# A change to a kernel

A Trainium2 kernel in Tile. Each change is traced through the code before it is run; then its result is given, and at the end why.

## The inputs

From the reference program:

~~~python
D_MODEL = 2048
BATCH = 1
SEQ = 512
DEPTH = 1
CTX_LEN = 256
GRID_W = 64
N_DIR = 2
D_MIX = D_MODEL
SSD_WIDTH = D_MIX // 2
GDN_WIDTH = D_MIX - SSD_WIDTH
SSD_HEAD_DIM = 64
SSD_HEADS = SSD_WIDTH // SSD_HEAD_DIM
SSD_GROUPS = 2
SSD_HEADS_PER_GROUP = SSD_HEADS // SSD_GROUPS
SSD_STATE = 128
SSD_CONV_DIM = SSD_WIDTH + 2 * SSD_GROUPS * SSD_STATE
GDN_HEAD_DIM = 128
GDN_HEADS = GDN_WIDTH // GDN_HEAD_DIM
GDN_CONV_DIM = 3 * GDN_WIDTH
CONV_K = 5
CHUNK = 128
EPS = 1e-6
OFF_XBC = D_MIX
OFF_DT = OFF_XBC + SSD_CONV_DIM
OFF_QKV = OFF_DT + N_DIR * SSD_HEADS
OFF_BETA = OFF_QKV + GDN_CONV_DIM
OFF_ALPHA = OFF_BETA + N_DIR * GDN_HEADS
IN_DIM = OFF_ALPHA + N_DIR * GDN_HEADS
DEPTH_2 = 2
N_MEM = 256
W_MEM = D_MODEL // 4
W_CONV = (D_MODEL - W_MEM) // 2
W_DIFF = D_MODEL - W_MEM - W_CONV
W_MIX = W_CONV + W_DIFF + W_MEM
CONV_GROUP_DIM = 128
CONV_GROUPS = W_CONV // CONV_GROUP_DIM
CONV_WIDTH = 3
DIFF_V_DIM = 128
DIFF_HALF_DIM = 64
MEM_HEAD_DIM = 128
def setup_inputs(seed=0):
    out = dict(first_inputs(seed))
    for name, value in second_inputs(seed + 1).items():
        if name != "x":
            out[name + "_2"] = value
    return out
def setup_inputs(seed=0):
    import zlib
    import numpy as np
    out = dict(_drawn_inputs(seed))
    spreads = {}
    factors = {'c_ctx': 3.634,
     'b_ada': 3.205,
     'conv_ssd_b': 5.177,
     'ssd_d': 3.224,
     'ssd_norm_w': 2.763,
     'gdn_norm_w': 4.775,
     'conv_b_2': 6.095,
     'diff_q_norm_g_2': 7.679,
     'diff_k_norm_g_2': 8.0,
     'lambda_k2_2': 5.373,
     'diff_head_norm_g_2': 7.5,
     'mem_norm_g_2': 8.0,
     'mem_q_norm_g_2': 8.0,
     'mem_k_norm_g_2': 8.0}
    for name, (base, spread) in spreads.items():
        noise = np.random.default_rng([zlib.crc32(name.encode()), seed]).standard_normal(out[name].shape)
        drawn = base * np.exp(spread * noise) if base else spread * noise
        out[name] = jnp.asarray(drawn.astype(out[name].dtype))
    for name, factor in factors.items():
        out[name] = (out[name] * factor).astype(out[name].dtype)
    return out
~~~

## The kernel

This version passes the check below. Parts that the changes do not touch are left out, as marked.

~~~python
import math
from functools import partial
from itertools import chain, zip_longest
from contextlib import ExitStack, contextmanager
import numpy as np
import concourse.bass as bass
import concourse.tile as tile
from concourse import mybir
F32 = mybir.dt.float32
F32R = mybir.dt.float32r
I32 = mybir.dt.int32
AF = mybir.ActivationFunctionType
ALU = mybir.AluOpType
AX = mybir.AxisListType
ADD, SUB, MUL, MAX, MIN = ALU.add, ALU.subtract, ALU.mult, ALU.max, ALU.min
P = 128
D = 2048
KT = 16
SEQ, CTX = 512, 256
EPS = 1e-6
GH = 8
AHEAD = {"ada": 200, "mem": 300, "A": 300, "z": 300, "S": 300, "C": 150, "o1": 300, "tm": 300, "fm": 300, "o2": 300}
ZFILL = {"keys": 2, "keys end": 2, "head": 1, "group": 2, "pair": (2, 2, 2, 4)}
# ... lines 24 to 30 stand in the diff
    m = {"ident": i == j, "LS": -1.0 * (i > j), "US": -1.0 * (i < j), "LI": i >= j, "UI": i <= j}
# ... lines 32 to 43 stand in the diff
    e2[np.arange(48), np.arange(48)] = 1.0
    e2[64 + np.arange(48), np.arange(48)] = 1.0
    sel = (np.arange(P)[:, None] % 32 == np.arange(2)[None, :]).astype(np.float32)
    return np.concatenate([cst, dist, e2, cut, sel], axis=1).astype(np.float32)
COLS = {}
_n = 0
for _name, _w in (
    ("pre", 16), ("post", 16), ("ssdn", 8), ("gdnn", 1), ("c", 16), ("cc", 16), ("bada", 48),
    ("dsk", 8), ("ng", 32), ("mng", 32), ("cw2", 36), ("cb2", 12),
    ("dqg", 2), ("dkg", 2), ("dhg", 2), ("mqg", 2), ("mkg", 2),
    ("csw", 60), ("csb", 12), ("cgw", 120),
):
# ... lines 56 to 58 left out
def lay_out(inp):
    a = {k: np.asarray(v) for k, v in inp.items()}
    def tiles(v):
        return v.reshape(-1, P).T
    def fm(w):
        n = w.shape[1] // P
        return np.ascontiguousarray(w.reshape(2, 8, P, n, P).transpose(3, 0, 2, 1, 4)).reshape(n, 2, P, 1024)
    def tm(w, g):
        n = w.shape[1] // g
        return np.ascontiguousarray(w.reshape(8, 2, P, n, g).transpose(3, 0, 2, 1, 4)).reshape(n, 8, P, 2 * g)
    o = {}
    o["xT"] = np.ascontiguousarray(a["x"][0].T).reshape(KT, P, SEQ)
    o["cT"] = np.ascontiguousarray(a["ctx"][0].T.reshape(8, 2, P, CTX).transpose(0, 2, 1, 3)).reshape(8, P, 512)
    o["mT"] = np.ascontiguousarray(a["mem_2"][0].T.reshape(8, 2, P, 256).transpose(0, 2, 1, 3)).reshape(8, P, 512)
    cw2 = a["conv_w_2"].reshape(2 * 3 * 6, P).T
    dup = lambda v: np.concatenate([v, v], axis=1).T
    cols = [
        tiles(a["pre_norm_w"]), tiles(a["post_norm_w"]), tiles(a["ssd_norm_w"]), tiles(a["gdn_norm_w"]),
        tiles(a["c"]), tiles(a["c_ctx"]), tiles(a["b_ada"]), tiles(np.repeat(a["ssd_d"][0], 64)), tiles(a["norm_g_2"]), tiles(a["mem_norm_g_2"]),
        cw2, tiles(a["conv_b_2"]), dup(a["diff_q_norm_g_2"]), dup(a["diff_k_norm_g_2"]),
        a["diff_head_norm_g_2"].T, a["mem_q_norm_g_2"].T, a["mem_k_norm_g_2"].T,
        tiles(a["conv_ssd_w"]), tiles(a["conv_ssd_b"]), tiles(a["conv_gdn_w"]),
    ]
    o["cols"] = np.ascontiguousarray(np.concatenate(cols, axis=1))
    db, gb = a["ssd_dt_bias"][0], a["gdn_dt_bias"][0]
    da, ga = a["ssd_a_log"][0], a["gdn_a_log"][0]
    o["rowp"] = np.concatenate(
        [db[0], gb[0], db[1], gb[1], da[0], ga[0], da[1], ga[1]]
        + [a[n][l] for l in range(2) for n in ("lambda_q1_2", "lambda_k1_2", "lambda_q2_2", "lambda_k2_2")]
    )[None, :].copy()
    w = a["w_in"][0]
    small = np.concatenate([w[:, 3584:3600], w[:, 6704:6712], w[:, 3600:3616], w[:, 6712:6720], w[:, 6688:6704]], axis=1)
    o["w_small"] = np.ascontiguousarray(small.reshape(2, 8, P, 64).transpose(0, 2, 1, 3)).reshape(2, P, 512)
    o["w_in"] = fm(np.concatenate([w[:, :3584], w[:, 3616:6688]], axis=1))
    o["w_out"] = fm(a["w_out"][0])
    wa = a["w_ada"][0].reshape(KT, P, 6, 1024)
    o["w_ada"] = np.ascontiguousarray(wa.transpose(2, 0, 1, 3))
    for l in range(2):
# ... lines 97 to 99 left out
        o[f"w_fm{l}"] = fm(np.concatenate([w[:, :3072], w[:, 5376:6144], w[:, 6656:]], axis=1))
        o[f"w_mkv{l}"] = tm(a["w_mem_kv_2"][l], 512)
        o[f"w_o{l}"] = fm(a["w_out_2"][l])
    o["cst"] = shape_constants()
    return o
class K:
    def __init__(self, tc, I, out):
        self.tc, self.nc, self.I, self.out = tc, tc.nc, I, out
        self.st, self.ld = tc.nc.scalar, tc.nc.sync
        self.queue = []
        self.part = "A"
# ... lines 111 to 125 left out
    def split(self, hi, lo, src, eng=None):
        nc = self.nc
        nc.scalar.copy(hi, src)
# ... lines 129 to 138 left out
    def proj_fm(self, outs, src, m=P, halves=(0, 1)):
        nc = self.nc
        for half in halves:
            hi, lo = self.wpiece(src[half], 8 * m)
            for ps, xh, xl in outs:
                for k in range(8):
                    kk = 8 * half + k
                    s = slice(k * m, (k + 1) * m)
# ... lines 147 to 149 left out
    def proj_tm(self, pss, src, g, xh, xl):
        nc = self.nc
        for pc in range(8):
            hi, lo = self.wpiece(src[pc], 2 * g)
            for t, ps in enumerate(pss):
                ts = slice(t * P, (t + 1) * P)
                for k in range(2):
                    kk = 2 * pc + k
                    s = slice(k * g, (k + 1) * g)
# ... lines 159 to 161 left out
    def psum(self, tag, name=None):
        return self.pp.tile([P, 512], F32, tag=tag, name=name or tag)
    def big(self, name, dt=F32):
        return self.xy.tile([P, 512], dt, tag="xy", name=name)
    def tmp(self, name, dt=F32):
        return self.wk.tile([P, 512], dt, tag="t", name=name)
    def small(self, shape, name):
        one = name in ("rx", "rt")
        return self.sm.tile(shape, F32, tag=f"{name}{int(np.prod(shape[1:]))}", name=name, bufs=1 if one else 2)
    def transposes(self, ps, src, n=4):
        for m in range(n):
            self.nc.tensor.transpose(ps[:, m * P:(m + 1) * P], src[:, m * P:(m + 1) * P], self.C["ident"])
    def rsqrt_small(self, out, src, scale, n):
        v, sh = self.nc.vector, list(out.shape)
        f = lambda t: t if len(sh) == 2 else t.rearrange("p (a b) -> p a b", a=sh[1])
        m = int(np.prod(sh[1:]))
        x, t = f(self.small([P, m], "rx")), f(self.small([P, m], "rt"))
        e = f(self.sm.tile([P, m], I32, tag=f"i{m}", name="ri", bufs=1))
        v.tensor_scalar(out=x, in0=src, scalar1=scale, scalar2=EPS, op0=MUL, op1=ADD)
# ... lines 181 to 190 left out
    def m4(self, name):
        return self.C[name].rearrange("p (o j) -> p o j", o=1).to_broadcast([P, 4, P])
    def first(self, out, src):
        with self.tc.high_priority(4000):
            self.nc.sync.dma_start(out=out, in_=src)
    def setup(self, ctx):
        nc, tc, I = self.nc, self.tc, self.I
        self.cp = ctx.enter_context(tc.tile_pool(name="cp", bufs=1))
        self.wst = ctx.enter_context(tc.tile_pool(name="wst", bufs=3))
        self.xy = ctx.enter_context(tc.tile_pool(name="xy", bufs=48))
        self.sm = ctx.enter_context(tc.tile_pool(name="sm1", bufs=4))
        self.dr = ctx.enter_context(tc.tile_pool(name="dr", bufs=1, space=bass.MemoryType.DRAM))
        self.cols = self.cp.tile([P, COLS["csw"]], F32, name="cols")
        self.first(self.cols, I["cols"][:, :COLS["csw"]])
        ident = self.cp.tile([P, P], F32, name="ident")
        self.first(ident, I["cst"][:, :P])
# ... lines 207 to 213 stand in the diff
        nc, I = self.nc, self.I
        nm = len(NCONST) * P
        def load(t, src):
            nc.sync.dma_start(out=t, in_=src)
            return t
# ... lines 219 to 227 stand in the diff
        nc.vector.tensor_scalar(out=self.negc, in0=self.negc, scalar1=-1.0, scalar2=None, op0=MUL)
        self.e2 = self.cp1.tile([P, 48], F32R, name="e2")
        nc.vector.tensor_copy(self.e2, load(self.tmp("e2r")[:, :48], I["cst"][:, nm + 896:nm + 944]))
        self.hcw = self.cp1.tile([P, 192], F32, name="hcw")
        cw = load(self.tmp("cw")[:, :192], I["cols"][:, COLS["csw"]:])
        nc.vector.tensor_scalar(out=self.hcw, in0=cw, scalar1=0.5, scalar2=None, op0=MUL)
        self.hcb = self.hcw[:, 60:72]
        lamv = load(self.tmp("lamr"), I["rowp"][:, 96:].to_broadcast([P, 512])).rearrange("p (a b d) -> p a b d", a=4, b=2)
        lm = self.wk.tile([P, 4, 64], F32, tag="t", name="lm")
        nc.vector.tensor_tensor(out=lm, in0=lamv[:, :, 0, :], in1=lamv[:, :, 1, :], op=MUL)
        ls = self.cp1.tile([P, 4], F32, name="ls")
        nc.vector.tensor_reduce(out=ls, in_=lm, axis=AX.X, op=ADD)
        le = self.cp1.tile([P, 4], F32, name="le")
        nc.scalar.activation(out=le, in_=ls, func=AF.Exp)
        self.nlam = self.cp.tile([P, 2], F32, name="nlam")
        self.lam_init = [0.8 - 0.6 * float(np.exp(-0.3 * l)) for l in range(2)]
# ... lines 244 to 249 left out
        ps = self.psum("g", "rsc")
# ... lines 251 to 258 left out
    def rstd_diag(self, sq, n, width, dg, cols=None):
# ... lines 260 to 263 left out
        for c in range(t):
            nc.vector.tensor_scalar(out=dg[:, c * P:(c + 1) * P], in0=self.C["ident"], scalar1=cols[:, c:c + 1], scalar2=None, op0=MUL)
        return dg
    def rstd_rows(self, dg, out):
        nc, n = self.nc, dg.shape[1]
        ps = self.psum("g", "rs")
        nc.tensor.matmul(ps[:, :n], lhsT=self.ones, rhs=dg, start=True, stop=True)
        nc.scalar.copy(out, ps[:, :n])
    def ada_setup(self):
# ... lines 273 to 277 left out
        th = self.cp1.tile([P, 32], F32, name="cth")
# ... lines 279 to 284 left out
        self.mod = self.cp1.tile([P, 32, 2], F32, name="mod")
        self.am = self.cp1.tile([P, KT, 2], F32, name="am")
    def ada_chunk(self, cch):
        nc = self.nc
        pss = [self.psum("ch", "ada") for _ in range(2)]
        for q in range(KT // 4):
            raws = []
            for k in range(4 * q, 4 * q + 4):
                with self.tc.high_priority(AHEAD["ada"]):
                    raw = self.wk.tile([P, 1024], F32, tag="ar", name="ar")
                    nc.sync.dma_start(out=raw, in_=self.I["w_ada"][cch, k])
# ... lines 296 to 307 left out
        for r, ps in zip(rows, pss):
            nc.scalar.copy(r, ps)
        yield
        tp = self.psum("g", "adat")
        for h in range(2):
            for t in range(4):
                c = 2 * (4 * h + t)
                nc.tensor.matmul(tp[:, c:c + 2], lhsT=rows[h][:, t * P:(t + 1) * P], rhs=self.sel32, start=True, stop=True)
        m = self.mod[:, cch * 8:(cch + 1) * 8, :]
        c0 = COLS["bada"] + cch * 8
        b = self.cols[:, c0:c0 + 8].rearrange("p (t o) -> p t o", o=1).to_broadcast([P, 8, 2])
        nc.vector.tensor_tensor(out=m, in0=tp[:, :16].rearrange("p (t s) -> p t s", s=2), in1=b, op=ADD)
    def gate_acc(self, i):
        nc = self.nc
        acc = self.wk.tile([P, 512], F32, tag="gacc", name="gacc")
        for k in range(KT):
            w = self.wk.tile([P, 512], F32, tag="gw", name="gw")
            nc.sync.dma_start(out=w, in_=self.I["w_ada"][4 + i // 2, k][:, (i % 2) * 512:(i % 2 + 1) * 512])
# ... lines 326 to 333 left out
        ps = self.psum("g", "gate")
# ... lines 335 to 339 left out
    def mem_prep(self):
        nc = self.nc
        self.mh, self.ml = [], []
        for t in range(8):
            x = self.tmp("mT")
            with self.tc.high_priority(AHEAD["mem"]):
                nc.sync.dma_start(out=x, in_=self.I["mT"][t])
# ... lines 347 to 359 left out
    def mem_proj(self, l, i, name):
        nc = self.nc
        pss = [self.psum("mm", name) for _ in range(2)]
        for pc in range(8):
            with self.tc.high_priority(AHEAD["mem"]):
# ... lines 365 to 367 left out
                nc.gpsimd.dma_start(out=raw, in_=self.I[f"w_mkv{l}"][i][pc])
                for k in range(2):
                    s, g = slice(k * 512, (k + 1) * 512), self.col("mng", l * 16 + 2 * pc + k)
                    nc.scalar.activation(out=hi[:, s], in_=raw[:, s], func=AF.Copy, scale=g)
                    nc.vector.scalar_tensor_tensor(out=lo[:, s], in0=raw[:, s], scalar=g, in1=hi[:, s].bitcast(F32), op0=MUL, op1=SUB)
            for t, ps in enumerate(pss):
                ts = slice(t * P, (t + 1) * P)
                for k in range(2):
                    kk, s = 2 * pc + k, slice(k * 512, (k + 1) * 512)
# ... lines 377 to 381 left out
    def mem_k(self, l):
# ... lines 383 to 386 left out
        for t in range(2):
            ss = self.small([P, 4], "mkss")
            for h in range(4):
                j = self.junk()
                nc.scalar.activation(out=j, in_=pss[t][:, h * P:(h + 1) * P], func=AF.Square,
                                     scale=self.mr[:, t:t + 1], accum_out=ss[:, h:h + 1])
# ... lines 393 to 396 left out
            nc.vector.tensor_tensor(out=kt.rearrange("p (h j) -> p h j", h=4), in0=pss[t].rearrange("p (h j) -> p h j", h=4),
                                    in1=r.rearrange("p (h o) -> p h o", o=1).to_broadcast([P, 4, P]), op=MUL)
# ... lines 399 to 409 left out
    def mem_v(self, l):
# ... lines 411 to 413 left out
        for t in range(2):
            e = self.tmp("mve")
            nc.scalar.activation(out=e, in_=pss[t], func=AF.Copy, scale=self.mr[:, t:t + 1])
            self.store(mvd[:, t, :], e)
    def junk(self):
        return self.wk.tile([P, P], F32, tag="junk", name="junk", bufs=2)
    def load_x(self):
# ... lines 421 to 423 left out
        for src, n, out, acc in (("cT", 8, self.cts, self.cacc), ("xT", 16, self.xts, self.xacc)):
            for t in range(n):
                big = src == "xT" and t < 15
                m = self.big("xT") if big else self.wk.tile([P, 512], F32, tag="xT2" if src == "xT" else "cT", name=src)
                nc.sync.dma_start(out=m, in_=self.I[src][t])
# ... lines 429 to 484 left out
        for half in range(2):
# ... lines 486 to 499 left out
    def tables(self, ph, ps):
# ... lines 501 to 511 left out
        T = lambda name, w=48: (self.ts if name in ("sp", "ncum", "dtd") else self.tb).tile([P, w, n], F32, tag=f"tab{name}{ph.name}", name=name)
# ... lines 513 to 532 left out
        sp = T("sp")
        nc.vector.scalar_tensor_tensor(out=sp, in0=x1, scalar=0.0, in1=pl, op0=MAX, op1=ADD)
        be = T("be", 16)
        nc.scalar.activation(out=be, in_=v[:, 48:64, :], func=AF.Tanh, scale=0.5)
        nc.vector.tensor_scalar(out=be, in0=be, scalar1=0.5, scalar2=0.5, op0=MUL, op1=ADD)
        G = W("G")
        negc = self.negc.rearrange("p (c o) -> p c o", o=1).to_broadcast([P, 48, n])
# ... lines 540 to 542 left out
        nc.tensor.matmul(cps[:, :24 * n], lhsT=self.C["UI"], rhs=Gf[:, :24 * n], start=True, stop=True)
        nc.tensor.matmul(cps[:, 24 * n:48 * n], lhsT=self.C["LI"], rhs=Gf[:, 24 * n:], start=True, stop=True)
# ... lines 545 to 549 left out
        ncum = T("ncum")
        nc.vector.tensor_scalar(out=ncum, in0=cum, scalar1=-1.0, scalar2=None, op0=MUL)
        dke = T("dke")
        nc.vector.tensor_tensor(out=dke, in0=tv, in1=cum, op=SUB)
        nc.scalar.activation(out=dke, in_=dke, func=AF.Exp)
        dec = T("dec")
# ... lines 556 to 558 left out
        nbe = T("nbe", 16)
# ... lines 560 to 562 left out
        dtd = T("dtd")
# ... lines 564 to 570 left out
        for c in range(n):
            nc.tensor.transpose(rps[:112, c * P:(c + 1) * P], cin[:, c, :], self.C["ident"])
        tok = ph.tok
        rh = self.tmp("rh", F32R)
        nc.scalar.copy(rh[:112, :tok], rps[:112, :tok])
        rows = (self.tb if ph.lat else self.ts).tile([P, tok], F32R, tag="tabrows" + ph.name, name="rows")
        nc.scalar.copy(rows[:64, :], rps[:64, :tok])
# ... lines 578 to 580 left out
    def row_bcast(self, out, ph, c, t0=0, n=None):
        n = n or ph.tok
        self.nc.tensor.matmul(out, lhsT=self.e2[:112, c:c + 1].to_broadcast([112, P]), rhs=ph.rows[:112, t0:t0 + n],
                              start=True, stop=True)
    def unit_rows(self, ph, u, d):
        ps = self.psum("g", "rows")
# ... lines 587 to 593 left out
    def ucol(self, ph, tab, c, u, bcast=True):
# ... lines 595 to 598 left out
        return v.rearrange("p (a o) -> p a o", o=1).to_broadcast([P, 4, P]) if bcast else v
    def conv_silu(self, ps, ph, widx, bidx, nt, out):
# ... lines 601 to 604 left out
        nc.scalar.copy(x, ps)
        bias = self.hcb[:, bidx:bidx + 1] if bidx is not None else 0.0
        nc.scalar.activation(out=acc, in_=ps, func=AF.Identity, scale=w(2), bias=bias)
# ... lines 608 to 617 left out
    def gdn_tile(self, which, h, phs, outs):
        t = which * 8 + h
        tg = self.targets(phs, "qkv")
        self.proj_fm(tg, self.I["w_in"][28 + t])
        for ph, (ps, _, _), out in zip(phs, tg, outs):
            self.conv_silu(ps, ph, 72 + t, None, 24, out)
    def unit_tile(self, name):
        return self.wk.tile([P, 512], F32, tag=f"in{name}", name=name)
# ... lines 626 to 633 left out
    def seg(self, ph, ps, c, u, name, cols=None):
        t = self.tmp(name)
        cols = self.ucol(ph, ph.ncum, c, u, False) if cols is None else cols
        for m in range(4):
            s = slice(m * P, (m + 1) * P)
            self.nc.scalar.activation(out=t[:, s], in_=ps[:, s], func=AF.Identity, bias=cols[:, m:m + 1])
        return t
    def stage_a(self, ph, u, kT):
        nc = self.nc
        v4 = lambda t: t.rearrange("p (m j) -> p m j", m=4)
# ... lines 644 to 646 left out
        for m in range(4):
            nc.scalar.activation(out=self.junk(), in_=tp[:, m * P:(m + 1) * P], func=AF.Square, accum_out=ss[:, m:m + 1])
# ... lines 649 to 651 left out
        nc.vector.tensor_tensor(out=v4(ktm), in0=v4(tp), in1=rk.rearrange("p (a o) -> p a o", o=1).to_broadcast([P, 4, P]), op=MUL)
        self.defer(lambda: self.stage_a2(ph, u, ktm))
    def stage_a2(self, ph, u, ktm):
        nc = self.nc
        v4 = lambda t: t.rearrange("p (m j) -> p m j", m=4)
# ... lines 657 to 659 left out
        nc.scalar.copy(kn, tp2)
# ... lines 661 to 663 left out
        R.A, R.Ad = self.diag_tile(f"A{ph.name}{u}")
# ... lines 665 to 672 left out
        for m in range(4):
            s = slice(m * P, (m + 1) * P)
            nc.tensor.matmul(kk[:, s], lhsT=kn[:, s], rhs=kn[:, s], start=True, stop=True)
        A = self.tmp("A")
        if ph.lat:
            nc.vector.tensor_tensor(out=A, in0=p1, in1=p2, op=MAX)
        else:
            nb = self.ucol(ph, ph.ncum, 40, u, False)
            for m in range(4):
                s = slice(m * P, (m + 1) * P)
                nc.vector.scalar_tensor_tensor(out=A[:, s], in0=rB[:, s], scalar=nb[:, m:m + 1], in1=p1[:, s], op0=ADD, op1=MAX)
        nc.scalar.activation(out=A, in_=A, func=AF.Exp, scale=-1.0)
# ... lines 685 to 689 left out
        nc.vector.tensor_tensor(out=A, in0=kk, in1=A, op=MUL)
        b1, b2 = self.tmp("b1"), self.tmp("b2")
        nc.gpsimd.tensor_tensor(out=v4(b1), in0=self.m4("LS"), in1=self.ucol(ph, ph.be, 0, u), op=MUL)
        nc.gpsimd.tensor_tensor(out=v4(b2), in0=self.m4("US"), in1=self.ucol(ph, ph.be, 8, u), op=MUL)
        nc.gpsimd.tensor_tensor(out=b1, in0=b1, in1=b2, op=ADD)
        nc.vector.tensor_tensor(out=A, in0=A, in1=b1, op=MUL)
        self.store(R.A, A)
        At = self.tmp("At")
        nc.vector.transpose(out=At, in_=A)
        self.store(At_dram, At)
    def diag_tile(self, name):
        t = self.dr.tile([1, 4 * (32 * 512 + 32)], F32, name=name)
        full = t[0, :P * 512].rearrange("(p w) -> p w", w=512)
        blocks = t.rearrange("o (b r) -> (o b) r", b=4)[:, :32 * 512].rearrange("b (i m j) -> b m i j", i=32, m=4)[:, :, :, :32]
        return full, blocks
    def solve(self, units):
        nc = self.nc
        M = self.sol.tile([P, 32, 32], F32, tag="solM", name="solM")
        T = self.sol.tile([P, 256], F32, tag="solT", name="solT")
# ... lines 709 to 715 left out
        for j in range(1, 31):
            r = 31 - j
            t = T[:, :r * j].rearrange("p (r c) -> p r c", c=j)
            nc.vector.tensor_tensor(out=t, in0=M[:, j + 1:, j:j + 1].to_broadcast([P, r, j]),
                                    in1=M[:, j:j + 1, 0:j].to_broadcast([P, r, j]), op=MUL)
# ... lines 721 to 729 left out
    def inverse(self, ph, u):
        nc = self.nc
        v4 = lambda t: t.rearrange("p (m j) -> p m j", m=4)
        R = ph.units[u]
        dx, l0 = R.dx
        xs = []
        for d in range(2):
            x = self.wk.tile([P, P], F32, tag=f"xd{d}", name=f"xd{d}")
            for b in range(4):
                r0 = 64 * d + l0 + 4 * b
                self.ld.dma_start(out=v4(x)[32 * b:32 * b + 32], in_=dx[r0:r0 + 4].rearrange("m (i j) -> i m j", i=32))
            xs.append(x)
        A = self.wk.tile([P, 512], F32, tag="ldA", name="ldA")
        self.ld.dma_start(out=A, in_=R.A)
        xf, xb = xs
        xt = self.wk.tile([P, P], F32, tag="xt", name="xt")
# ... lines 746 to 806 stand in the diff
        v4 = lambda t: t.rearrange("p (m j) -> p m j", m=4)
        R = ph.units[u]
        ms = [slice(m * P, (m + 1) * P) for m in range(4)]
        T = self.inverse(ph, u)
        self.flush()
        kn = self.wk.tile([P, 512], F32, tag="ldkn", name="ldkn")
        self.ld.dma_start(out=kn, in_=R.kn)
        ktm = self.wk.tile([P, 512], F32, tag="ldktm", name="ldktm")
        self.ld.dma_start(out=ktm, in_=R.ktm)
        ke, vb, at, qd = [], [], [], []
        for d in range(2):
            t = self.wk.tile([P, 512], F32, tag="ke", name="ke") if d == 0 else ktm
            nc.gpsimd.tensor_tensor(out=v4(t), in0=v4(ktm), in1=self.ucol(ph, ph.dke, 24 * d + 16, u), op=MUL)
# ... lines 820 to 822 left out
        for d in range(2):
            t = self.wk.tile([P, 512], F32, tag=f"vb{d}", name=f"vb{d}")
            nc.vector.tensor_tensor(out=v4(t), in0=v4(vp), in1=self.ucol(ph, ph.be, 8 * d, u), op=MUL)
            vb.append(t)
        if ph.lat:
# ... lines 828 to 830 left out
            for m in range(4):
                nc.scalar.activation(out=self.junk(), in_=qp[:, ms[m]], func=AF.Square, accum_out=ssq[:, m:m + 1])
# ... lines 833 to 837 left out
            for m in ms:
                nc.tensor.matmul(qk[:, m], lhsT=kn[:, m], rhs=qT[:, m], start=True, stop=True)
            nc.vector.tensor_tensor(out=DT, in0=qk, in1=DT, op=MUL)
            for d, mk in ((0, "UI"), (1, "LI")):
                t = self.wk.tile([P, 512], F32, tag="at", name="at") if d == 0 else DT
                nc.gpsimd.tensor_tensor(out=v4(t), in0=v4(DT), in1=self.m4(mk), op=MUL)
                at.append(t)
                rp = self.unit_rows(ph, u, d)
                e = self.tmp("eR")
                nc.scalar.activation(out=e, in_=rp, func=AF.Exp)
# ... lines 848 to 853 left out
        for i in range(ph.n):
            for hl, h in enumerate(heads):
                steps = []
                for d in range(2):
                    ch = i if d == 0 else ph.n - 1 - i
                    m = ch if ph.lat else 2 * hl + ch
                    steps.append(self.chunk(ph, d, h, ch, ms[m], i, T[d], kn, ke[d], vb[d], at, qd, po if ph.lat else None, done))
# ... lines 861 to 865 left out
        for m in range(4):
            nc.scalar.activation(out=self.junk(), in_=po[:, ms[m]], func=AF.Square, accum_out=sso[:, m:m + 1])
# ... lines 868 to 874 left out
        nc.vector.tensor_tensor(out=v4(o), in0=v4(po), in1=f.rearrange("p (a o) -> p a o", o=1).to_broadcast([P, 4, P]), op=MUL)
        self.defer(lambda: self.stage_c2(u, o))
    def stage_c2(self, u, o):
# ... lines 878 to 881 left out
        nc.scalar.activation(out=oT, in_=op, func=AF.Copy, scale=self.col("gdnn"))
        self.store(self.yd[8 + u], oT)
    def chunk(self, ph, d, h, ch, m, i, T, kn, ke, vb, at, qd, o, done):
        nc = self.nc
        if i == 0 and not ph.lat:
            self.S[d][h] = self.wk.tile([P, P], F32, tag="S", name="S")
        S = self.S[d][h]
        ps = self.psum("ch", f"ch")
        first = i == 0 and not ph.lat
        c = 24 * d + 16 + h
        if first:
            r = vb[:, m]
        else:
            nc.tensor.matmul(ps[:, 0:P], lhsT=kn[:, m], rhs=S, start=True, stop=True)
# ... lines 896 to 898 left out
        nc.tensor.matmul(ps[:, P:2 * P], lhsT=T[:, m], rhs=r, start=True, stop=True)
        vn = self.wk.tile([P, P], F32, tag=f"vn", name="vn")
        nc.scalar.copy(vn, ps[:, P:2 * P])
        if ph.lat:
            if not done:
                done.append(nc.tensor.matmul(o[:, m], lhsT=qd[d][:, m], rhs=S, start=True, stop=False).ins)
            else:
                with self.tc.issue_after(done[0]):
                    nc.tensor.matmul(o[:, m], lhsT=qd[d][:, m], rhs=S, start=False, stop=False)
        yield
        last = ph.lat and i == ph.n - 1
        if not last:
            nc.tensor.matmul(ps[:, 2 * P:3 * P], lhsT=ke[:, m], rhs=vn, start=True, stop=True)
            if first:
                nc.vector.tensor_copy(S, ps[:, 2 * P:3 * P])
            else:
                nc.vector.scalar_tensor_tensor(out=S, in0=S, scalar=ph.dec[:, c, ch:ch + 1], in1=ps[:, 2 * P:3 * P], op0=MUL, op1=ADD)
        if ph.lat:
            nc.tensor.matmul(o[:, m], lhsT=at[d][:, m], rhs=vn, start=False, stop=last and d == 1)
    def ssd_tile(self, t, phs, outs):
        tg = self.targets(phs, "xbc")
        self.proj_fm(tg, self.I["w_in"][16 + t])
        for ph, (ps, _, _), out in zip(phs, tg, outs):
            self.conv_silu(ps, ph, t, t, 12, out)
    def ssd_states(self, g, btm, xtm, hp):
# ... lines 924 to 926 left out
        for ph in (self.pc, self.pl):
            n = ph.n
            for i in range(n - 1 if ph.lat else n):
                for d in range(2):
                    ch = i if d == 0 else n - 1 - i
                    c0 = 24 * d + 8 * g
                    b8 = lambda tab: tab[:, c0:c0 + 8, ch:ch + 1].to_broadcast([P, 8, 64])
# ... lines 934 to 938 left out
                    if h[d] is None:
                        nc.scalar.copy(new, st)
# ... lines 941 to 948 left out
    def ssd_group(self, g):
        nc, wk = self.nc, self.wk
        pl, both = self.pl, (self.pl, self.pc)
        v4 = lambda t: t.rearrange("p (m j) -> p m j", m=4)
# ... lines 953 to 958 left out
        for ph in both:
# ... lines 960 to 962 left out
            nc.scalar.copy(b, tp[:, :ph.tok])
        cb = wk.tile([P, 512], F32, tag="cb", name="cb")
        def products():
            cbp = self.psum("g", "cbp")
            for c in range(4):
                s = slice(c * P, (c + 1) * P)
                nc.tensor.matmul(cbp[:, s], lhsT=bT["l"][:, s], rhs=cT[:, s], start=True, stop=True)
            nc.scalar.copy(cb, cbp)
        def x_tokens(t, xT):
            for ph in both:
                tp = self.psum("g", "xtp")
                self.transposes(tp, xT[ph.name], ph.n)
                nc.scalar.copy(xtm[ph.name][:, :, t * P:(t + 1) * P], tp[:, :ph.tok].rearrange("p (c j) -> p c j", c=ph.n))
# ... lines 976 to 989 left out
        for pr in range(4):
            yd = self.psum("ch", "yd")
            for e in range(2):
# ... lines 993 to 999 left out
                for m in range(4):
                    s = slice(m * P, (m + 1) * P)
# ... lines 1002 to 1005 left out
                nc.gpsimd.tensor_tensor(out=v4(b1), in0=self.m4("LI"), in1=self.scol(pl.sp, 24 + hc), op=MUL)
                for m in range(4):
                    s = slice(m * P, (m + 1) * P)
                    nc.vector.scalar_tensor_tensor(out=b1[:, s], in0=self.C["UI"], scalar=pl.sp[:, hc, m:m + 1],
# ... lines 1010 to 1019 left out
            for d in range(2):
# ... lines 1021 to 1025 left out
                rp = self.psum("g", "rp2")
                c0 = 24 * d + 8 * g + 2 * pr
                sel = self.wk.tile([112, 2, 64], F32R, tag="sel", name="sel")
                nc.vector.tensor_copy(sel, self.e2[:112, c0:c0 + 2].bitcast(F32).rearrange("p (a o) -> p a o", o=1).to_broadcast([112, 2, 64]))
                nc.tensor.matmul(rp, lhsT=sel.rearrange("p a j -> p (a j)"), rhs=pl.rows[:112, :], start=True, stop=True)
                eR = self.tmp("eR")
                nc.scalar.activation(out=eR, in_=rp, func=AF.Exp)
# ... lines 1033 to 1043 left out
    def ssd_rstd(self, g):
        sq = self.zp.tile([P, 512], F32, tag="t", name="sqr")
        self.ld.dma_start(out=sq, in_=self.rbd[g])
        dg = self.rstd_diag(sq, 512, 512, self.zp.tile([P, 512], F32, tag="t", name="rdiag"))
        def rest():
            rb = self.zp.tile([P, 512], F32, tag="t", name="rb")
# ... lines 1050 to 1052 left out
    def scol(self, tab, c):
        return tab[:, c, :].rearrange("p (a o) -> p a o", o=1).to_broadcast([P, 4, P])
    def z_tile(self, t):
        nc = self.nc
        tg = self.targets((self.pl,), "z")
        ps = tg[0][0]
        for half in range(2):
            part, self.part = self.part, "z"
            self.proj_fm(tg, self.I["w_in"][t], halves=(half,))
            self.part = part
            if half:
                th = self.zp.tile([P, 512], F32, tag="t", name="zth")
                nc.scalar.activation(out=th, in_=ps, func=AF.Tanh, scale=0.5)
# ... lines 1066 to 1068 left out
    def work(self, name, bufs):
        @contextmanager
        def scope():
            with self.tc.tile_pool(name=name, bufs=1) as p:
                old, self.wk = getattr(self, "wk", None), Work(p, bufs)
                yield
                self.wk = old
        return scope()
# ... lines 1077 to 1079 left out
    def block1(self):
# ... lines 1081 to 1085 left out
        with ExitStack() as st:
            self.cp1 = st.enter_context(tc.tile_pool(name="cp1", bufs=1))
            dram = lambda n, sh: self.dr.tile(sh, F32, name=n)
            self.zd, self.yd, self.rbd = dram("zd", [16, P, 512]), dram("yd", [16, P, 512]), dram("rbd", [2, P, 512])
            self.S = [[None] * GH for _ in range(2)]
# ... lines 1091 to 1098 left out
            with self.work("wk0", {"t": 3, "acc": 3, "rx": 1, "rc": 1, "ar": 9, "cT": 8, "xT2": 1}):
# ... lines 1100 to 1111 left out
            self.tb = st.enter_context(tc.tile_pool(name="tb", bufs=1))
            self.zp = Work(st.enter_context(tc.tile_pool(name="zp", bufs=1)), {"t": 3, "junk": 1})
            self.rest = chain(*(self.z_tile(t) for t in range(16)))
            sol = st.enter_context(ExitStack())
            self.sol = Work(sol.enter_context(tc.tile_pool(name="sol", bufs=1)), {})
            self.ts = sol.enter_context(tc.tile_pool(name="ts", bufs=1))
            with self.work("wkA", {"t": 10, "inkT": 2, "inkTc": 1, "junk": 2}):
                with self.work("wkT", {"t": 4, "s": 9}):
# ... lines 1120 to 1130 left out
                    if p == 2:
                        self.solve(pl.units[0:4])
                self.fill(ZFILL["keys end"])
                self.flush()
            self.solve(pc.units)
            self.part = "S"
            with self.work("wkS", {"t": 5, "hp": 9, "sel": 1, "bt": 2}):
                self.ssd_group(0)
                self.solve(pl.units[4:8])
                self.fill(ZFILL["group"])
                self.ssd_group(1)
                self.flush()
# ... lines 1143 to 1149 stand in the diff
                    for j in range(2):
                        u = 2 * p + j
                        qT = self.unit_tile("qT")
                        self.gdn_tile(0, u, (pl,), (qT,))
                        self.stage_c(pl, u, ls[j], qT)
                        if p == 3 and j == 0:
                            old, self.wk = self.wk, self.zp
                            self.yh, self.yl = self.y1(range(8))
                            self.wk = old
                    if p == 0:
                        self.ssd_rstd(1)
                    self.fill(ZFILL["pair"][p])
# ... lines 1162 to 1172 left out
    def sq_add(self, acc, src, first, eng=None):
        nc = self.nc
        if first:
# ... lines 1176 to 1208 left out
    def merge1(self):
        nc = self.nc
        self.part = "o1"
        with self.work("wkO", {"t": 5, "junk": 2, "acc": 2, "sql": 2, "rO": 1, "gacc": 4, "gw": 4}):
            ahead = [self.psum("mm", "o1") for _ in range(3)]
            for m, ps in enumerate(ahead):
                self.proj_fm([(ps, self.yh, self.yl)], self.I["w_out"][m], halves=(0,))
# ... lines 1216 to 1220 left out
            for m in range(16):
                ps = ahead[m] if m < 3 else self.psum("mm", "o1")
                self.proj_fm([(ps, yh, yl)], self.I["w_out"][m], halves=(1,) if m < 3 else (0, 1))
# ... lines 1224 to 1237 left out
            for k in range(16):
                xr = self.wk.tile([P, 512], F32, tag="xr", name="xr", bufs=4)
                nc.sync.dma_start(out=xr, in_=self.I["xT"][k])
# ... lines 1241 to 1245 left out
    def next_x(self, l, k, x, acc):
# ... lines 1247 to 1250 left out
        nc.scalar.activation(out=h, in_=x, func=AF.Copy, scale=g)
# ... lines 1252 to 1263 left out
    def head_norm(self, pss, nseg, w, out):
# ... lines 1265 to 1268 left out
        for t in range(4):
            nc.scalar.activation(out=out[t], in_=pss[t], func=AF.Copy, scale=self.rc2[:, t:t + 1])
            j = self.wk.tile([P, 512], F32, tag="t", name="hj")[:, :n]
            nc.scalar.activation(out=j, in_=out[t], func=AF.Square)
            nc.vector.tensor_reduce(out=ss[:, t * nseg:(t + 1) * nseg], in_=v(j), axis=AX.X, op=ADD)
        r = self.small([P, 4 * nseg], "hr")
        self.rsqrt_small(r, ss, 1.0 / w, 4 * nseg)
        for t in range(4):
            rb = r[:, t * nseg:(t + 1) * nseg].rearrange("p (s o) -> p s o", o=1).to_broadcast([P, nseg, w])
            nc.vector.tensor_tensor(out=v(out[t]), in0=v(out[t]), in1=rb, op=MUL)
    def qk_group(self, l, src, gain, name):
# ... lines 1280 to 1285 left out
        for h in range(3):
            ps = self.psum("g", "qkT")
            for t in range(4):
                nc.tensor.transpose(ps[:, t * P:(t + 1) * P], tmt[:, t, h * P:(h + 1) * P], self.C["ident"])
# ... lines 1290 to 1294 left out
            for c in range(2):
                r, o, lo = slice(64 * c, 64 * c + 64), slice(64 - 64 * c, 128 - 64 * c), los[c]
                if gain is None:
                    nc.scalar.copy(st[c][r], ps[r])
                    nc.vector.tensor_tensor(out=lo[r], in0=ps[r], in1=st[c][r].bitcast(F32), op=SUB)
                    nc.gpsimd.dma_start(out=st[c][o], in_=lo[r])
                else:
                    nc.scalar.activation(out=st[c][r], in_=ps[r], func=AF.Copy, scale=gain[r])
# ... lines 1303 to 1307 left out
    def v_group(self, src):
        pss = self.tm_group(src, 384)
        v = self.wk.tile([P, 4, 384], F32, tag="vtm", name="vtm")
        for t in range(4):
            self.nc.scalar.activation(out=v[:, t, :], in_=pss[t], func=AF.Copy, scale=self.rc2[:, t:t + 1])
        return v
    def keys_first(self, pt, n):
# ... lines 1315 to 1317 left out
        self.nc.scalar.copy(e[:, :n * P], tp[:, :n * P])
# ... lines 1319 to 1324 left out
    def diff_head(self, l, h, q, k, v, hl):
# ... lines 1326 to 1328 left out
        nm = len(NCONST) * P
        nc.sync.dma_start(out=bias, in_=self.I["cst"][:, nm:nm + 896])
# ... lines 1331 to 1333 left out
        for qc in range(4):
            qs = slice(qc * P, (qc + 1) * P)
            ps_ = []
            mx, s = self.small([P, 2], "mx"), self.small([P, 2], "ps")
            for c in range(2):
# ... lines 1339 to 1344 left out
                nc.vector.tensor_tensor_reduce(out=p, in0=sc, in1=bias[:, b0:b0 + 512], scale=1.0, scalar=-3.0e38,
# ... lines 1346 to 1361 left out
    def diff_out(self, p, r, v, hl, o, ss, qc):
        nc, qs = self.nc, slice(qc * P, (qc + 1) * P)
# ... lines 1364 to 1369 left out
    def diff_end(self, l, o, ss, y):
# ... lines 1371 to 1374 left out
        v4 = o.rearrange("p (m j) -> p m j", m=4)
# ... lines 1376 to 1396 left out
                nc.tensor.transpose(ps[:, t * P:(t + 1) * P], tmt[t][:, hs], self.C["ident"])
# ... lines 1398 to 1428 left out
        ps = self.psum("mm", "fm")
        e = self.wk.tile([P, 512], F32, tag="fe", name="fe")
        for half in range(2):
# ... lines 1432 to 1507 left out
    def tile(self, shape, dt, tag, name):
        return self.pool.tile(shape, dt, tag=tag, name=name, bufs=self.bufs[tag])
# ... lines 1510 to 1512 left out
    def tile(self, shape, dt, tag, name, bufs=None):
        return self.pool.tile(shape, dt, tag=tag, name=name, bufs=self.b.get(tag, bufs or 1))
# ... lines 1515 to 1527 left out
def kernel(**inputs):
# ... lines 1529 to 1532 left out
    I = {n: nc.dram_tensor(n, a.shape, mybir.dt.from_np(a.dtype), kind="ExternalInput").ap() for n, a in arrays.items()}
# ... lines 1534 to 1538 left out
~~~

## The check

Each version is built for the chip and then run in the instruction-level simulator with its race detector on. The run must end, and the outputs must be finite and agree with the reference within bounds. A version can fail by a data race, a semaphore race, a deadlock, NaN or inf, wrong values, a read of memory that it has not written, or a refusal by the build. The simulator fills memory that was never written with NaN and refuses most reads of bytes that still belong to an earlier tile. Tile gives a tile its slot at its first write; tiles of one tag take their slots in the order in which the code first writes them, while other ready work may be reordered; a deadlock over slots is found when the kernel is built.

## Change 1, to the kernel above

~~~diff
--- before.py
+++ after.py
@@ -24,7 +24,8 @@
 FFILL = {"q": 2, "k": 2, "queries": 1, "mem q": 2, "mem queries": 1}
 CONST_STEP, MEM_STEP, LOAD_STEP = 8, 3, 4
 MEM_LOADS = 9
-NCONST = ["ident", "LS", "US", "LI", "UI", "C32", "C64", "H32", "P32", "H64"]
+NCONST = ["ident", "LS", "US", "LI", "UI"]
+NCUT = 32 + 32 + 64 + 64 + 2
 def shape_constants():
     i = np.arange(P)[:, None]
     j = np.arange(P)[None, :]
@@ -32,12 +33,10 @@
     fold = lambda a, s: a.reshape(P, P // s, s).any(axis=1)
     for s in (32, 64):
         bi, bj = i // s, j // s
-        m[f"C{s}"] = (bi // 2 == bj // 2) & (bi != bj)
         dia = bi == bj
         m[f"H{s}"] = dia & np.where(bi % 2 == 0, i >= j, i <= j)
         m[f"Y{s}"] = (dia & np.where(bi % 2 == 1, i >= j, i <= j)).T
-    m["P32"] = i // 32 == (j // 32 ^ 1)
-    cut = np.concatenate([fold(m["H32"], 32), fold(m["Y32"], 32), fold(m["Y64"], 64), 1 - i // 32 % 2, i // 32 % 2], axis=1)
+    cut = np.concatenate([fold(m["H32"], 32), fold(m["Y32"], 32), fold(m["H64"], 64), fold(m["Y64"], 64), 1 - i // 32 % 2, i // 32 % 2], axis=1)
     cst = np.concatenate([m[n].astype(np.float32) for n in NCONST], axis=1)
     dist = np.abs(np.arange(P)[:, None] - (np.arange(896)[None, :] - 384)).astype(np.float32)
     e2 = np.zeros((P, 48), np.float32)
@@ -207,7 +206,7 @@
         self.C = {"ident": ident}
         nm = len(NCONST) * P
         self.sel32 = self.cp.tile([P, 2], F32, name="sel32")
-        self.first(self.sel32, I["cst"][:, nm + 1074:nm + 1076])
+        self.first(self.sel32, I["cst"][:, nm + 944 + NCUT:nm + 946 + NCUT])
         self.ones = self.cp.tile([P, P], F32, name="ones")
         nc.vector.memset(self.ones, 1.0)
     def constants(self):
@@ -219,9 +218,9 @@
         cst = load(self.cp1.tile([P, nm - P], F32, name="cst"), I["cst"][:, P:nm])
         for i, n in enumerate(NCONST[1:]):
             self.C[n] = cst[:, i * P:(i + 1) * P]
-        cut = load(self.cp1.tile([P, 130], F32, name="cut"), I["cst"][:, nm + 944:nm + 1074])
-        self.cut = {"H32": cut[:, 0:32], "Y32": cut[:, 32:64], "Y64": cut[:, 64:128]}
-        self.even32, self.odd32 = cut[:, 128:129], cut[:, 129:130]
+        cut = load(self.cp1.tile([P, NCUT], F32, name="cut"), I["cst"][:, nm + 944:nm + 944 + NCUT])
+        self.cut = {"H32": cut[:, 0:32], "Y32": cut[:, 32:64], "H64": cut[:, 64:128], "Y64": cut[:, 128:192]}
+        self.even32, self.odd32 = cut[:, 192:193], cut[:, 193:194]
         self.rowp = load(self.cp1.tile([P, 96], F32, name="rowp"), I["rowp"][:, :96].to_broadcast([P, 96]))
         self.negc = self.cp1.tile([P, 48], F32, name="negc")
         nc.scalar.activation(out=self.negc, in_=self.rowp[:, 48:96], func=AF.Exp)
@@ -746,61 +745,53 @@
         nc.vector.transpose(out=xt, in_=xb)
         nc.vector.tensor_tensor(out=xf, in0=xf, in1=xt, op=ADD)
         nc.vector.transpose(out=xb, in_=xf)
-        ms = [slice(m * P, (m + 1) * P) for m in range(4)]
         tag = lambda n, w: self.wk.tile([P, w], F32, tag=n, name=n)
         cut = lambda t, w: t.rearrange("p (m j) -> p m j", j=w)
-        full = lambda t, w: t.rearrange("p (m o j) -> p m o j", o=1, j=w).to_broadcast([P, 4, P // w, w])
-        wide = lambda t, w: t.rearrange("p (m b j) -> p m b j", m=4, j=w)
         rep = lambda t: t.rearrange("p (o j) -> p o j", o=1).to_broadcast([P, 4, t.shape[1]])
-        mask = lambda n, w: self.C[n].rearrange("p (o b j) -> p o b j", o=1, j=w).to_broadcast([P, 4, P // w, w])
         half = lambda t, h: t.rearrange("p (m b j) -> p m b j", m=4, j=32)[:, :, h, :]
+        def blocks(out, lhsT, rhs, w, other):
+            for m in range(4):
+                c = slice(m * w, (m + 1) * w)
+                for b in range(P // w):
+                    r, o = slice((b ^ other) * w, (b ^ other) * w + w), slice(b * w, (b + 1) * w)
+                    l = lhsT[r, c] if lhsT.shape[1] < 512 else lhsT[r, m * P + b * w:m * P + b * w + w]
+                    nc.tensor.matmul(out[o, c], lhsT=l, rhs=rhs[r, c], start=True, stop=True)
         N, Nt = tag("N", 256), tag("Nt", 256)
         for t, x in ((N, xf), (Nt, xb)):
             for h, e in enumerate((self.even32, self.odd32)):
-                nc.gpsimd.tensor_scalar(out=half(t, h), in0=cut(x, 32), scalar1=e, scalar2=None, op0=MUL)
-        Cs, H = self.tmp("Cs"), self.tmp("H")
-        nc.gpsimd.tensor_tensor(out=v4(Cs), in0=v4(A), in1=self.m4("C32"), op=MUL)
-        nc.gpsimd.tensor_tensor(out=wide(H, 32), in0=full(xf, 32), in1=mask("H32", 32), op=MUL)
+                nc.scalar.activation(out=half(t, h), in_=cut(x, 32), func=AF.Copy, scale=e)
         hy, Rc = tag("w", 256), tag("Rc", P)
         Hc, Yc = hy[:, 0:P], hy[:, P:]
         nc.vector.tensor_tensor(out=cut(Yc, 32), in0=cut(xb, 32), in1=rep(self.cut["Y32"]), op=MUL)
         nc.vector.tensor_tensor(out=cut(Hc, 32), in0=cut(xf, 32), in1=rep(self.cut["H32"]), op=MUL)
         ps = self.psum("g", "inv32")
-        rp, zp, ztp = ps[:, 0:P], ps[:, P:2 * P], ps[:, 2 * P:3 * P]
-        for m in range(4):
-            c = slice(m * 32, (m + 1) * 32)
-            nc.tensor.matmul(rp[:, c], lhsT=Cs[:, ms[m]], rhs=Yc[:, c], start=True, stop=True)
-        Rf = self.tmp("Rf")
+        rp, ztp = ps[:, 0:P], ps[:, P:2 * P]
+        blocks(rp, A, Yc, 32, 1)
         nc.scalar.copy(Rc, rp)
-        nc.vector.tensor_tensor(out=wide(Rf, 32), in0=full(rp, 32), in1=mask("P32", 32), op=MUL)
-        for m in range(4):
-            c = slice(m * 32, (m + 1) * 32)
-            nc.tensor.matmul(zp[:, c], lhsT=Rf[:, ms[m]], rhs=Hc[:, c], start=True, stop=True)
-        for m in range(4):
-            c = slice(m * 32, (m + 1) * 32)
-            nc.tensor.matmul(ztp[:, c], lhsT=H[:, ms[m]], rhs=Rc[:, c], start=True, stop=True)
-        for t, z in ((N, zp), (Nt, ztp)):
+        blocks(ztp, Hc, Rc, 32, 0)
+        zp = self.psum("g", "inv32z")[:, :P]
+        blocks(zp, Rc, Hc, 32, 1)
+        for t, z in ((Nt, ztp), (N, zp)):
             for h, e in enumerate((self.odd32, self.even32)):
                 nc.vector.scalar_tensor_tensor(out=half(t, h), in0=cut(z, 32), scalar=e, in1=half(t, h), op0=MUL, op1=ADD)
-        Cs, H = self.tmp("Cs"), self.tmp("H")
-        nc.gpsimd.tensor_tensor(out=v4(Cs), in0=v4(A), in1=self.m4("C64"), op=MUL)
-        nc.vector.tensor_tensor(out=wide(H, 64), in0=full(N, 64), in1=mask("H64", 64), op=MUL)
-        Yc, Rc = tag("w", 256), tag("w", 256)
+        Yc, Hc, Rc = tag("w", 256), tag("w", 256), tag("w", 256)
         nc.vector.tensor_tensor(out=cut(Yc, 64), in0=cut(Nt, 64), in1=rep(self.cut["Y64"]), op=MUL)
+        nc.vector.tensor_tensor(out=cut(Hc, 64), in0=cut(N, 64), in1=rep(self.cut["H64"]), op=MUL)
         ps = self.psum("g", "inv64")
         rp, ztp = ps[:, 0:256], ps[:, 256:512]
-        for m in range(4):
-            c = slice(m * 64, (m + 1) * 64)
-            nc.tensor.matmul(rp[:, c], lhsT=Cs[:, ms[m]], rhs=Yc[:, c], start=True, stop=True)
+        blocks(rp, A, Yc, 64, 1)
         nc.scalar.copy(Rc, rp)
-        tf, tb = [self.wk.tile([P, 512], F32, tag=n, name=n) for n in ("tf", "tb")]
-        nc.gpsimd.tensor_tensor(out=wide(tf, 64), in0=full(Nt, 64), in1=mask("UI", 64), op=MUL)
-        nc.gpsimd.tensor_tensor(out=wide(tb, 64), in0=full(Nt, 64), in1=mask("LI", 64), op=MUL)
-        for m in range(4):
-            c = slice(m * 64, (m + 1) * 64)
-            nc.tensor.matmul(ztp[:, c], lhsT=H[:, ms[m]], rhs=Rc[:, c], start=True, stop=True)
-        nc.scalar.copy(wide(tf, 64)[:64, :, 1, :], cut(ztp, 64)[:64])
-        nc.scalar.copy(wide(tb, 64)[64:, :, 0, :], cut(ztp, 64)[64:])
+        tf, tb = self.T[0]
+        self.T.reverse()
+        wide = lambda t: t.rearrange("p (m b j) -> p m b j", m=4, j=64)
+        for t, mask in ((tf, "UI"), (tb, "LI")):
+            for b in range(2):
+                r = slice(64 * b, 64 * b + 64)
+                k = self.C[mask][r, 64 * b:64 * b + 64].rearrange("p (o j) -> p o j", o=1).to_broadcast([64, 4, 64])
+                nc.gpsimd.tensor_tensor(out=wide(t)[r, :, b, :], in0=cut(Nt, 64)[r], in1=k, op=MUL)
+        blocks(ztp, Hc, Rc, 64, 0)
+        nc.scalar.copy(wide(tf)[:64, :, 1, :], cut(ztp, 64)[:64])
+        nc.scalar.copy(wide(tb)[64:, :, 0, :], cut(ztp, 64)[64:])
         return tf, tb
     def stage_c(self, ph, u, vT, qT=None):
         nc = self.nc
@@ -1143,7 +1134,12 @@
             sol.close()
             two = {n: 2 for n in ("inqT", "invT", "ldkn")}
             self.part = "C"
-            with self.work("wkC", {"t": 5, "junk": 1, "r": 3, "vn": 3, "S": 8, "w": 2, **two}):
+            with self.work("wkC", {"t": 5, "junk": 1, "r": 3, "vn": 3, "S": 8, "w": 3, **two}):
+                self.T = [[self.wk.tile([P, 512], F32, tag=f"T{n}{i}", name=f"T{n}") for n in "fb"] for i in range(2)]
+                for f, b in self.T:
+                    w = lambda t: t.rearrange("p (m b j) -> p m b j", m=4, j=64)
+                    nc.gpsimd.memset(w(f)[64:, :, 0, :], 0.0)
+                    nc.gpsimd.memset(w(b)[:64, :, 1, :], 0.0)
                 for p in range(4):
                     c, ls = self.pair_tiles(2, p, "vT")
                     self.stage_c(pc, p, c)
~~~

### Trace

1. The hunks, in order.
- `NCONST` shrinks from 10 names to 5, so `nm` is 640; `NCUT` is 194.
- `shape_constants` drops `C32`, `C64`, `P32` and adds a folded `H64` to `cut`.
- The `sel32` load moves to `nm + 944 + NCUT`.
- The `cut` tile in `cp1` grows to 194 columns; `even32` and `odd32` move to 192 and 193.
- `inverse` replaces masked 128-row matmuls by `blocks` (32- and 64-row tiles), moves the `N`/`Nt` fill to ScalarE, adds PSUM tile `inv32z` (tag `g`), adds a fourth `w` tile, and takes `tf`, `tb` from `self.T`.
- `wkC` raises `w` to 3 slots and allocates four tiles `Tf0`, `Tb0`, `Tf1`, `Tb1` with GpSimd memsets.

2. Do the constant offsets agree? The array is `cst` (640), `dist` (896), `e2` (48), `cut`, `sel` (2). `cut` starts at `nm + 944` and has 32+32+64+64+1+1 = 194 columns, so `sel` lies at `nm + 1138 : nm + 1140`, which is the new load. The slices 0:32, 32:64, 64:128, 128:192, 192, 193 follow the order of the concatenation. `m["H64"]` is still built in the loop over `s`. Printed uses of `self.C` name only `ident`, `LS`, `US`, `LI`, `UI`, all kept.

3. The ScalarE fill. `activation(out=half(t, h), in_=cut(x, 32), func=AF.Copy, scale=e)` has out and in of shape [128, 4, 32] in SBUF and a [128, 1] fp32 pointer scale, which an ACTIVATE accepts. With h = 0 and 1 all 256 columns of `N` and `Nt` are written before the vector update reads them, with the values the GpSimd multiply gave.

4. Are the 32-blocks the old products? `blocks(rp, A, Yc, 32, 1)`:
- m=0, b=0: r=32:64, o=0:32, lhsT `A[32:64, 0:32]`, rhs `Yc[32:64, 0:32]`.
- m=2, b=1: r=0:32, o=32:64, lhsT `A[0:32, 288:320]`, columns 64:96.
- m=3, b=3: r=64:96, o=96:128, lhsT `A[64:96, 480:512]`, columns 96:128.

The old `C32` kept exactly row block `b ^ 1` for column block `b`, so the sums are equal. For `ztp`, the old `H` was `xf` times the block-diagonal `H32`; its block (b, b) is `Hc[b*32:(b+1)*32, c]`, and `other=0` picks that. For `zp`, the old `Rf` held `rp` in row block `b ^ 1` of column block `b`; `Rc` is the copy of `rp` and `other=1` picks those rows. `Hc` and `Rc` have 128 columns, so the `< 512` branch is taken; only `A` has 512. Each call covers all 128 partitions and 128 columns.

5. The 64-blocks. m=0, b=0: lhsT `A[64:128, 0:64]`, out `rp[0:64, 0:64]`; m=3, b=1: lhsT `A[0:64, 448:512]`, out `rp[64:128, 192:256]`. That is the `C64` selection. `Hc` is `N` times folded `H64`, the diagonal block of the removed `H`. Both products match.

6. Are the operands legal? lhsT and rhs share `r`, and starts are 0, 32, 64, 96, the positions that the Trainium skill, "TensorE: Matmul & The Clock Gate", gives for row and column tiles. Outputs are fp32 in one bank. Every matmul has `start=True, stop=True`; the flag clears written-bits and leaves neighbouring data, and nothing accumulates here.

7. Do two row tiles collide in PSUM? The Trainium skill, "PSUM — Partial Sum Buffer", reports an error for two TensorE writes from different row tiles of one tiling mode into one bank and quadrant, and quotes a vendor warning worded for the whole bank. Queue order does not close this case, so each bank is traced.
- Inside `blocks(rp, A, Yc, 32, 1)`: quadrant 0 gets row tile 32 only, quadrant 1 row tile 0, quadrant 2 row tile 96, quadrant 3 row tile 64, for all four m. No quadrant sees two row tiles.
- `ztp` shares the bank and swaps the mapping (quadrant 0 from row tile 0). Every `ztp` matmul reads `Rc`, written by `nc.scalar.copy(Rc, rp)`, which waits for all 16 `rp` matmuls. That copy orders the two sets.
- `zp` follows `ztp` on TensorE with no wait and swaps back, but it is the separate tile `inv32z`, a different bank while both live.
- `inv64`: quadrants 0–1 come from row tile 64 and quadrants 2–3 from row tile 0; `ztp` again sits behind `nc.scalar.copy(Rc, rp)`.

By the measured unit, bank and quadrant, every pair is disjoint or ordered. Under the whole-bank wording, consecutive b inside one call would conflict; that remains the open risk.

8. Slots of `w`, three of 1 KiB. First writes per call: `hy` slot 1, `Yc` slot 2, `Hc` slot 3, `Rc` needs a free one. The last readers of `hy` are the `zp` matmuls, which precede the `N` update and do not depend on the second `Rc`. `Yc` is also free once the 64-level `rp` matmuls end. The next call's `hy` then finds a slot. No cycle forms.

9. Slots of `g`. The slot count is left out. The loop now reads `(Nt, ztp)` before `(N, zp)`, so `inv32` can be released without `inv32z`, and `inv64` is first written after both updates feed `Yc`. The extra tile needs no slot held by something that waits on it.

10. Who writes every byte of `tf` and `tb`? For `tf`: rows 0:64 block 0 and rows 64:128 block 1 by the GpSimd multiply, rows 0:64 block 1 by the ScalarE copy, rows 64:128 block 0 by `memset(w(f)[64:, :, 0, :], 0.0)`, where `UI` was zero. For `tb`: the diagonals likewise, rows 64:128 block 0 by the copy, rows 0:64 block 1 by the memset, where `LI` was zero. The inputs `cut(Nt, 64)[r]` and `k` start on the output's partition and lie in SBUF. No GpSimd instruction reads the memset bytes; TensorE does, through a tracked dependency.

11. Reuse of `self.T`. Call 1 takes pair 0, call 2 pair 1, call 3 pair 0, and so on to the twelfth call. The zero blocks are never overwritten. The lines that drive the `chunk` generators are left out; `po` is read directly after them in `stage_c`, so `T` is consumed before its pair returns, and the rewrite is an ordinary write after read on one tile. Removing `Cs`, `H`, `Rf` only lowers demand on tag `t`.

12. Space. Per partition, `wkC` gains 4096 B for `T` and 1024 B for `w`; `cst` loses 2560 B and `cut` gains 256 B: net 2816 B. The total cannot be formed from the printed lines.

13. Weighing. No certain fault turned up: offsets, products, coverage and slots all close. Possible faults, by likelihood: a conflict report for row tiles in different quadrants of one bank (step 7), then a refusal for space or for a tiled operand. The riskiest new access is `blocks(ztp, Hc, Rc, 32, 0)` into the bank of `rp`, closed by `nc.scalar.copy(Rc, rp)`, with `zp` kept apart by `self.psum("g", "inv32z")`. The version is expected to pass.

Verdict before the run: it passes the check (chance of passing: 62 in 100).

### Result

The version passed the check.

## Why change 1 passed

A near version failed with a data race:

~~~text
PsumBankConflict: PSUM bank conflict (core 0): PE WRITE(inv32_7798) and the earlier PE WRITE(inv32_7798) both use PSUM bank 4, partitions 0-31, and nothing orders them: the earlier instruction is PE instruction #3679 and engine PE is only synchronized with PE instructions through #3657. PSUM collision: two Tensor Engine matmuls from different row tiles (stationary operands at SBUF partitions 0 and 32, tiling mode 32x32) write the same PSUM bank quadrant (partitions 0-31 and 0-31) without ordering. The PE array runs different row tiles of one tiling mode concurrently; on trn2 this is NRT error 1004 (PSUM_COLLISION) at 4 or more fp32 columns per matmul and silently wrong sums at 1-2 columns.
[cut]
~~~

From that version to this one:

~~~diff
--- before.py
+++ after.py
@@ -766,8 +766,9 @@
         nc.vector.tensor_tensor(out=cut(Hc, 32), in0=cut(xf, 32), in1=rep(self.cut["H32"]), op=MUL)
         ps = self.psum("g", "inv32")
-        rp, zp, ztp = ps[:, 0:P], ps[:, P:2 * P], ps[:, 2 * P:3 * P]
+        rp, ztp = ps[:, 0:P], ps[:, P:2 * P]
         blocks(rp, A, Yc, 32, 1)
         nc.scalar.copy(Rc, rp)
         blocks(ztp, Hc, Rc, 32, 0)
+        zp = self.psum("g", "inv32z")[:, :P]
         blocks(zp, Rc, Hc, 32, 1)
         for t, z in ((Nt, ztp), (N, zp)):
~~~

The weak place is the chain of tiled TensorE writes in `inverse`. In `blocks(ztp, Hc, Rc, 32, 0)` PSUM partitions 0-31 are written from the row tile at SBUF partition 0; in `blocks(zp, Rc, Hc, 32, 1)` the same partitions are written from the row tile at 32. Both calls read `Hc` and `Rc`, and neither reads what the other writes, so nothing lies between them but queue order.

The rule comes from the message and agrees with the Trainium skill, "PSUM — Partial Sum Buffer": two matmuls from different row tiles of one tiling mode must not write one bank and quadrant unordered.

The near version kept `zp` at `ps[:, P:2 * P]` and `ztp` at `ps[:, 2 * P:3 * P]` of one tile. Its message names two writes to `inv32_7798`, bank 4, partitions 0-31, stationary operands at partitions 0 and 32. The message does not name the calls, but the code leaves one pair, a `ztp` and a `zp` matmul: only `ztp` writes partitions 0-31 from row tile 0, and the copy into `Rc` orders `rp` before it; at 32 columns each it falls in the message's error 1004 case.

The line `zp = self.psum("g", "inv32z")[:, :P]` puts `zp` in its own tile and bank. `rp` and `ztp` still share `inv32`, but every `ztp` matmul reads `Rc`, whose copy waits for all 16 `rp` matmuls. The vendor wording in that skill page covers the whole bank, the message only the quadrant; the chip was not run.

The trace in hindsight. One clause is false: step 9 says that both updates feed `Yc` before `inv64` is first written, but the 64-level `Yc` reads only `Nt`, and the update of `N` from `zp` feeds `Hc`; the verdict did not rest on it. Step 7 decided it: it mapped row tiles to quadrants, found the copy into `Rc` ordering `rp` before `ztp`, and named `inv32z` as what separates `zp`, the fault of the near version. The result settles, for the check only, the whole-bank doubt of step 7, the legality of the tiled operands in step 6 and the space of step 12. Step 9 rested on the left-out slot count of `g`, step 11 on the left-out lines that drive `chunk`, and step 12 on a total that could not be formed. Whether writes to different quadrants of one bank are safe on the chip is not run.

To carry over. When 128-row matmuls are split into 32- or 64-row tiles, list for each PSUM bank and quadrant which row tile writes it. Where the row tile changes, check for a real dependency between the two writes that runs through another engine, as the copy into `Rc` does, or a separate PSUM tile.
